# A change to a kernel

A Trainium2 kernel in Tile. Each change is traced through the code before it is run; then its result is given, and at the end why.

## The inputs

From the reference program:

~~~python
D_MODEL = 1024
BATCH = 1
SEQ = 512
DEPTH = 1
N_MEM = 256
D_FF = 2816
D_CONV = D_MODEL
CONV_WIDTH = 31
D_SGU = D_MODEL
SGU_GROUPS = 4
CHUNK = 128
X_HEADS = 4
X_HEAD_DIM = D_MODEL // X_HEADS
D_IN = 2 * D_CONV + 2 * D_SGU + 2 * D_MODEL
EPS_RMS = 1e-6
EPS_LN = 1e-5
kernel_name = "hybrid_conformer_gmlp_memxattn_block"
_drawn_inputs = setup_inputs
def setup_inputs(seed: int = 0) -> dict:
    key = jax.random.key(seed)
    ks = jax.random.split(key, 32)
    def dense(k, shape, fan_in):
        return jax.random.normal(k, shape, jnp.float32) * (fan_in ** -0.5)
    def gain(k, shape):
        return 1.0 + 0.02 * jax.random.normal(k, shape, jnp.float32)
    def small(k, shape):
        return 0.02 * jax.random.normal(k, shape, jnp.float32)
    L = DEPTH
    return {
        "x": jax.random.normal(ks[0], (BATCH, SEQ, D_MODEL), jnp.float32),
        "mem": jax.random.normal(ks[1], (BATCH, N_MEM, D_MODEL), jnp.float32),
        "ffn1_norm": gain(ks[2], (L, D_MODEL)),
        "ffn1_w_gu": dense(ks[3], (L, D_MODEL, 2 * D_FF), D_MODEL),
        "ffn1_w_down": dense(ks[4], (L, D_FF, D_MODEL), D_FF),
        "mix_norm": gain(ks[5], (L, D_MODEL)),
        "w_in": dense(ks[6], (L, D_MODEL, D_IN), D_MODEL),
        "b_in": small(ks[7], (L, D_IN)),
        "conv_w": dense(ks[8], (L, CONV_WIDTH, D_CONV), CONV_WIDTH),
        "conv_b": small(ks[9], (L, D_CONV)),
        "conv_ln_g": gain(ks[10], (L, D_CONV)),
        "conv_ln_b": small(ks[11], (L, D_CONV)),
        "w_a_out": dense(ks[12], (L, D_CONV, D_MODEL), D_CONV),
        "sgu_ln_g": gain(ks[13], (L, D_SGU)),
        "sgu_ln_b": small(ks[14], (L, D_SGU)),
        "sgu_w": dense(ks[15], (L, SGU_GROUPS, CHUNK, CHUNK), CHUNK),
        "sgu_b": gain(ks[16], (L, SGU_GROUPS, CHUNK)),
        "w_b_out": dense(ks[17], (L, D_SGU, D_MODEL), D_SGU),
        "w_out": dense(ks[18], (L, D_MODEL, D_MODEL), D_MODEL),
        "xattn_norm": gain(ks[19], (L, D_MODEL)),
        "mem_norm": gain(ks[20], (L, D_MODEL)),
        "w_q": dense(ks[21], (L, D_MODEL, D_MODEL), D_MODEL),
        "w_kv": dense(ks[22], (L, D_MODEL, 2 * D_MODEL), D_MODEL),
        "w_o": dense(ks[23], (L, D_MODEL, D_MODEL), D_MODEL),
        "ffn2_norm": gain(ks[24], (L, D_MODEL)),
        "ffn2_w_gu": dense(ks[25], (L, D_MODEL, 2 * D_FF), D_MODEL),
        "ffn2_w_down": dense(ks[26], (L, D_FF, D_MODEL), D_FF),
        "final_norm": gain(ks[27], (D_MODEL,)),
    }
def setup_inputs(seed=0):
    import zlib
    import numpy as np
    out = dict(_drawn_inputs(seed))
    spreads = {}
    factors = {'ffn1_norm': 6.219,
     'mix_norm': 4.545,
     'b_in': 4.824,
     'conv_b': 16.87,
     'conv_ln_g': 49.438,
     'conv_ln_b': 47.773,
     'sgu_ln_g': 21.979,
     'sgu_ln_b': 22.479,
     'sgu_b': 8.0,
     'xattn_norm': 8.0,
     'mem_norm': 8.0,
     'ffn2_norm': 24.282,
     'final_norm': 30.436}
    for name, (base, spread) in spreads.items():
        noise = np.random.default_rng([zlib.crc32(name.encode()), seed]).standard_normal(out[name].shape)
        drawn = base * np.exp(spread * noise) if base else spread * noise
        out[name] = __import__('jax').numpy.asarray(drawn.astype(out[name].dtype))
    for name, factor in factors.items():
        out[name] = (out[name] * factor).astype(out[name].dtype)
    return out
~~~

## The kernel

This version passes the check below. Parts that the changes do not touch are left out, as marked.

~~~python
import math
from collections import deque
from contextlib import ExitStack
import concourse.bass as bass
import concourse.tile as tile
from concourse import mybir
from concourse.masks import make_identity
from concourse._compat import with_exitstack
F32 = mybir.dt.float32
F32R = mybir.dt.float32r
AF = mybir.ActivationFunctionType
ALU = mybir.AluOpType
PSUM = bass.MemoryType.PSUM
P = 128
D = 1024
T = 512
NM = 256
DT = D // P
TT = T // P
MT = NM // P
DFF = 2816
FT = DFF // P
CW = 31
GROUPS = 4
GD = D // GROUPS
HEADS = 4
HD = D // HEADS
EPS_RMS = 1e-6
EPS_LN = 1e-5
HT2 = T // 2
NPL = 6
NPAIR = FT - NPL
CHUNKS = ((0, 2), (2, 4), (4, 6), (6, 8), (8, 11))
MM_US, SPLIT_US, OP_US = 0.65, 1.14, 0.66
VECS = [("ffn1_norm", 8), ("mix_norm", 8), ("xattn_norm", 8), ("mem_norm", 8), ("ffn2_norm", 8),
# ... lines 36 to 41 left out
NV = _o
VW = 416
@with_exitstack
def conformer_layer(ctx: ExitStack, tc: tile.TileContext, xT, memT, vecs, rows, w_gp1, w_gs1, w_dn1, w_in_f, w_in_t,
                    w_a, w_b, sgu_wT, w_out, w_q, w_k, w_v, w_o, w_gp2, w_gs2, w_dn2, outT):
    nc = tc.nc
    V, S, G, PE = nc.vector, nc.scalar, nc.gpsimd, nc.tensor
    const = ctx.enter_context(tc.tile_pool(name="const", bufs=1))
    per = ctx.enter_context(tc.tile_pool(name="per", bufs=1))
    ps = ctx.enter_context(tc.tile_pool(name="ps", bufs=6, space=PSUM))
    ps2 = ctx.enter_context(tc.tile_pool(name="ps2", bufs=2, space=PSUM))
    vec = const.tile([P, VW], F32, name="vec")
    h = const.tile([P, DT, T], F32, name="h")
    ident = const.tile([P, P], F32, name="ident")
    ones = const.tile([P, P], F32, name="ones")
    avg = const.tile([P, P], F32, name="avg")
    mhalf = vec[:, NV:NV + TT]
    make_identity(nc, ident)
    G.memset(ones, 1.0)
    G.memset(avg, 1.0 / D)
    G.memset(mhalf, -0.5)
    per.tile([P, 24], F32, name="fill")
    pool = {}
    evs = [7]
    def stage(stack, sizes, n_ev):
        for name in sizes:
            pool[name] = stack.enter_context(tc.tile_pool(name=name, bufs=1, reuse_waits="tile"))
        evs[0] = n_ev
    def col(name, i):
        return vec[:, VOFF[name] + i:VOFF[name] + i + 1]
    def ev(name, n=T, dt=F32):
        return pool["tmp"].tile([P, n], dt, tag="ev", name=name, bufs=evs[0])
    def wfetch(srcs, name):
        raw = pool["wpool"].tile([P, 1024], F32, tag="raw", name=name, bufs=4)
        n = 0
        for src in srcs:
            m = src.shape[1] * src.shape[2]
            nc.sync.dma_start(out=raw[:, n:n + m], in_=src.rearrange("p k c -> p (k c)"))
            n += m
        return raw[:, :n]
    def wsplit(raw, c, name):
        n = raw.shape[1]
        hi = pool["wpool"].tile([P, 1024], F32R, tag="whi", name=name + "h", bufs=3)[:, :n]
        lo = pool["wpool"].tile([P, 1024], F32R, tag="wlo", name=name + "l", bufs=3)[:, :n]
        S.copy(out=hi, in_=raw)
        V.tensor_tensor(out=lo, in0=raw, in1=hi.bitcast(F32), op=ALU.subtract)
        return hi.rearrange("p (k c) -> p k c", c=c), lo.rearrange("p (k c) -> p k c", c=c)
    def wload(src, name):
        return wsplit(wfetch([src], name), src.shape[2], name)
    def mm3(out, whi, wlo, ahi, alo, start, stop):
        PE.matmul(out, whi, ahi, start=start, stop=False)
        PE.matmul(out, whi, alo, start=False, stop=False)
        PE.matmul(out, wlo, ahi, start=False, stop=stop)
    soon, later = deque(), deque()
    room = [None]
    def spend(us):
        if room[0] is not None:
            room[0] = min(room[0], 4.0) - us
            while (soon or later) and room[0] > 0:
                steps = soon or later
                used = next(steps[0], None)
                if used is None:
                    steps.popleft()
                    continue
                room[0] -= used
                if steps is later and len(steps) > 1:
                    steps[0], steps[1] = steps[1], steps[0]
    def finish(steps):
        while steps:
            for _ in steps.popleft():
                pass
    def new_ps(name):
        return ps.tile([P, T], F32, tag="mm", name=name)
    def part(acc, wsrc, ahi, alo, k0, k1, name):
        nk = wsrc.shape[1]
        whi, wlo = wload(wsrc[:, k0:k1, :], f"{name}w{k0}")
        for k in range(k0, k1):
            mm3(acc, whi[:, k - k0, :], wlo[:, k - k0, :], ahi[k], alo[k], k == 0, k == nk - 1)
        spend(SPLIT_US - MM_US * (k1 - k0) * acc.shape[1] / T)
    def linear(wsrc, ahi, alo, name, n=T):
        nk = wsrc.shape[1]
        acc = new_ps(name)[:, :n]
        for k0 in range(0, nk, 8):
            part(acc, wsrc, ahi, alo, k0, min(nk, k0 + 8), name)
        return acc
    def linear_pair(wsrcs, ahi, alo, name):
        accs = [new_ps(f"{name}{i}") for i in range(2)]
        for k0 in range(0, DT, DT // 2):
            ks = slice(k0, k0 + DT // 2)
            whi, wlo = wsplit(wfetch([w[:, ks, :] for w in wsrcs], f"{name}w{k0}"), P, f"{name}w{k0}")
            for k in range(k0, k0 + DT // 2):
                for i in range(2):
                    c = i * DT // 2 + k - k0
                    mm3(accs[i], whi[:, c, :], wlo[:, c, :], ahi[k], alo[k], k == 0, k == DT - 1)
        return accs
    def linear_rows(wsrc, ahi, alo, ntok, name):
        nk = wsrc.shape[1]
        accs = [new_ps(f"{name}{t}") for t in range(ntok)]
        for k0 in range(0, nk, 2):
            whi, wlo = wload(wsrc[:, k0:k0 + 2, :], f"{name}w{k0}")
            for k in (k0, k0 + 1):
                for t in range(ntok):
                    a_h, a_l = ahi[k][:, t * P:(t + 1) * P], alo[k][:, t * P:(t + 1) * P]
                    PE.matmul(accs[t], a_h, whi[:, k - k0, :], start=k == 0, stop=False)
                    PE.matmul(accs[t], a_h, wlo[:, k - k0, :], start=False, stop=False)
                    PE.matmul(accs[t], a_l, whi[:, k - k0, :], start=False, stop=k == nk - 1)
            spend(SPLIT_US - MM_US * 2 * ntok)
        return accs
    def split(hi, lo, src):
        S.copy(out=hi, in_=src)
        V.tensor_tensor(out=lo, in0=src, in1=hi.bitcast(F32), op=ALU.subtract)
    def split_scaled(hi, lo, src, g):
        S.activation(hi, src, AF.Copy, scale=g)
        V.scalar_tensor_tensor(out=lo, in0=src, scalar=g, in1=hi.bitcast(F32), op0=ALU.mult, op1=ALU.subtract)
    def add_square(acc, src, first):
        if first:
            S.activation(acc, src, AF.Square)
        else:
            sq = ev("sq", acc.shape[1])
            S.activation(sq, src, AF.Square)
            V.tensor_tensor(out=acc, in0=acc, in1=sq, op=ALU.add)
    def pow_mhalf(ms, n, name):
        r = per.tile([P, TT], F32, tag="rcol", name=name, bufs=3)[:, :n]
        G.tensor_tensor(out=r, in0=ms, in1=mhalf[:, :n], op=ALU.pow)
        return r
    def rstat(accs, n, eps, name, copy=True):
        nt = n // P
        pc = ps2.tile([P, T], F32, tag="st", name=name + "c")[:, :nt]
        for t in range(nt):
            for i, acc in enumerate(accs):
                PE.matmul(pc[:, t:t + 1], acc[:, t * P:(t + 1) * P], avg[:, 0:1], start=i == 0, stop=i == len(accs) - 1)
        ms = per.tile([P, TT], F32, tag="ms", name=name + "m", bufs=2)[:, :nt]
        V.tensor_scalar(out=ms, in0=pc, scalar1=eps, scalar2=None, op0=ALU.add)
        rc = pow_mhalf(ms, nt, name + "r")
        dg = ev(name + "d", n)
        for t in range(nt):
            V.tensor_scalar(out=dg[:, t * P:(t + 1) * P], in0=ident, scalar1=rc[:, t:t + 1], scalar2=None, op0=ALU.mult)
        pb = ps2.tile([P, T], F32, tag="st", name=name + "b")[:, :n]
        PE.matmul(pb, ones, dg, start=True, stop=True)
        if not copy:
            return rc, pb
        rb = per.tile([P, n], F32, tag=f"rb{n}", name=name + "rb", bufs=1)
        S.copy(out=rb, in_=pb)
        return rc, rb
    def new_acc(name):
        return per.tile([P, T], F32, tag="acc", name=name, bufs=1)
    def slot(name, dt=F32):
        return pool["big"].tile([P, T], dt, tag="s", name=name, bufs=50)
    def pair(name):
        return slot(name + "h", F32R), slot(name + "l", F32R)
    def add_half(m, pd, ts=slice(0, T)):
        V.scalar_tensor_tensor(out=h[:, m, ts], in0=pd, scalar=0.5, in1=h[:, m, ts], op0=ALU.mult, op1=ALU.add)
    FFN_POOLS = ("xops", "wp", "wt", "wr", "wtt", "fp", "tmp")
    def raw2(name):
        return pool["wr"].tile([P, 2048], F32, tag="r", name=name, bufs=2)
    def tt(name):
        return pool["wtt"].tile([P, 1024], F32R, tag="t", name=name, bufs=8)
    def pt6(name, dt=F32R):
        return pool["wp"].tile([P, 1536], dt, tag="p", name=name, bufs=4)
    def t8(name):
        return pool["wt"].tile([P, 2048], F32, tag="t", name=name, bufs=1)
    def f4(name):
        return pool["fp"].tile([P, 2, T], F32R, tag="f", name=name, bufs=6)
    def b128(t):
        return t.rearrange("p (k c) -> p k c", c=P)
    def plain_x():
        his = [f4(f"xh{i}") for i in range(4)]
        los = [pt6(f"xl{i}") for i in range(3)]
        return [his[k // 2][:, k % 2, :] for k in range(DT)], [los[k // 3][:, k % 3 * T:(k % 3 + 1) * T] for k in range(DT)]
    def plain_split(raw, name, src=None):
        hi, lo = tt(name + "h"), tt(name + "l")
        if src is None:
            split(hi, lo, raw)
        else:
            S.copy(out=hi, in_=raw)
            S.activation(lo, raw, AF.Copy, scale=-1.0)
            G.dma_start(out=lo, in_=src, accum_op=ALU.add)
        return b128(hi), b128(lo)
    def plain_mm(accs, w, xh, xl, kh, ks, gu=(0, 1)):
        whi, wlo = w
        for i in gu:
            for k in ks:
                kk = kh * 4 + k
                mm3(accs[i], whi[:, i * 4 + k, :], wlo[:, i * 4 + k, :], xh[kk], xl[kk], kk == 0, kk == DT - 1)
    def plain_up(w_gp, j, xh, xl, by_dma):
        raw = raw2(f"pw{j}")
        nc.sync.dma_start(out=raw, in_=w_gp[j])
        accs = [new_ps(f"pl{j}{i}") for i in range(2)]
        for kh in range(2):
            s = slice(kh * 1024, (kh + 1) * 1024)
            w = plain_split(raw[:, s], f"pw{j}{kh}", w_gp[j][:, s] if by_dma else None)
            plain_mm(accs, w, xh, xl, kh, range(4))
        return accs
    def plain_f(accs, rb, fd, i):
        pg, pu = accs
        g1 = ev("g1")
        u1 = ev("u1")
        if rb is not None:
            V.tensor_tensor(out=g1, in0=pg, in1=rb, op=ALU.mult)
            S.activation(g1, g1, AF.Silu)
            V.tensor_tensor(out=u1, in0=pu, in1=rb, op=ALU.mult)
            V.tensor_tensor(out=u1, in0=g1, in1=u1, op=ALU.mult)
        else:
            S.activation(g1, pg, AF.Silu)
            V.tensor_tensor(out=u1, in0=pu, in1=g1, op=ALU.mult)
        split(fd[0][:, i, :], fd[1][:, i, :], u1)
    OPS = ("a11", "a21", "a12", "a22", "m7", "m6", "m5", "m3")
    def normed(g, rb, tf, pf):
        x, src = [], []
        for i in range(4):
            if i < 2:
                la, lb = tf[:, i * 1024:i * 1024 + T], tf[:, i * 1024 + T:(i + 1) * 1024]
            elif i == 2:
                la, lb = pf[:, :T], pf[:, T:1024]
            else:
                la, lb = pf[:, 1024:], ev("lb")
            for t, k in ((la, 2 * i), (lb, 2 * i + 1)):
                V.scalar_tensor_tensor(out=t, in0=h[:, k, :], scalar=col(g, k), in1=rb, op0=ALU.mult, op1=ALU.mult)
            hi, lo = (pool["xops"].tile([P, 8 * HT2], F32R, tag="x", name=f"x{c}{i}", bufs=8) for c in "hl")
            if i < 3:
                lab = tf[:, i * 1024:(i + 1) * 1024] if i < 2 else pf[:, :1024]
                split(hi[:, :1024], lo[:, :1024], lab)
            else:
                split(hi[:, :T], lo[:, :T], la)
                split(hi[:, T:1024], lo[:, T:1024], lb)
            x.append((hi, lo))
            src.append((la, lb))
        return x, src
    def operands(x, src):
        out = []
        for (hi, lo), (la, lb) in zip(x, src):
            a11, a21, a12, a22 = la[:, :HT2], la[:, HT2:], lb[:, :HT2], lb[:, HT2:]
            ma, mb = ev("ma"), ev("mb")
            m7, m6, s1, r = ma[:, :HT2], ma[:, HT2:], mb[:, :HT2], mb[:, HT2:]
            V.tensor_tensor(out=m7, in0=a11, in1=a21, op=ALU.subtract)
            V.tensor_tensor(out=s1, in0=a21, in1=a22, op=ALU.subtract)
            V.tensor_tensor(out=m6, in0=s1, in1=a11, op=ALU.subtract)
            V.tensor_tensor(out=r, in0=a12, in1=m6, op=ALU.add)
            split(hi[:, 4 * HT2:6 * HT2], lo[:, 4 * HT2:6 * HT2], ma)
            nh, nl = hi[:, 6 * HT2:], lo[:, 6 * HT2:]
            S.activation(nh, mb, AF.Copy, scale=-1.0)
            V.scalar_tensor_tensor(out=nl, in0=mb, scalar=-1.0, in1=nh.bitcast(F32), op0=ALU.mult, op1=ALU.subtract)
            out.append({n: (hi[:, c * HT2:(c + 1) * HT2], lo[:, c * HT2:(c + 1) * HT2]) for c, n in enumerate(OPS)})
        return out
    def strassen_w(src, name):
        raw = raw2(name)
        nc.sync.dma_start(out=raw, in_=src)
        ph, pl = pt6(name + "ph"), pt6(name + "pl")
        n = 1536
        S.copy(out=ph, in_=raw[:, :n])
# ... lines 292 to 310 left out
        return out
    def prod(bank, w, x, nm, start):
        wn, xn = nm
        whi, wlo = w[wn]
        for i in range(4):
            ahi, alo = x[i][xn]
            PE.matmul(bank, whi[:, i, :], ahi, start=start and i == 0, stop=False, skip_group_check=True)
            PE.matmul(bank, whi[:, i, :], alo, start=False, stop=False, skip_group_check=True)
            PE.matmul(bank, wlo[:, i, :], ahi, start=False, stop=i == 3, skip_group_check=True)
    def strassen_double(srcs, x, name):
        bx, by, bv, bz = (new_ps(name + c) for c in "xyvz")
        a, b, v, z = (ev(name + "s" + c) for c in "abvz")
        for i, src in enumerate(srcs):
# ... lines 324 to 335 left out
        S.copy(out=z, in_=bz)
# ... lines 337 to 341 left out
    def double_f(srcs, x, fd, name):
        c11, c21, n12, n22 = strassen_double(srcs, x, name)
        for half, (u, g) in enumerate(((c11, n12), (c21, n22))):
            S.activation(g, g, AF.Silu, scale=-1.0)
            V.tensor_tensor(out=u, in0=u, in1=g, op=ALU.mult)
            s = slice(half * HT2, (half + 1) * HT2)
            u3 = u.rearrange("p (i t) -> p i t", i=2)
            split(fd[0][:, :, s], fd[1][:, :, s], u3)
    def new_f(d):
        return f4(f"fh{d}"), f4(f"fl{d}")
    def down_w(w_dn, q, c0, c1, name):
        nk = (c1 - c0) * 2
        per_block = 1024 // (nk * P)
        raw = raw2(name)[:, :2 * nk * P]
# ... lines 356 to 365 left out
    def down_mm(out, w, fds, ks, ts=slice(0, T)):
        nk = 2 * len(fds)
        for k in ks:
            fh, fl = fds[k // 2]
            mm3(out, w[0][:, k, :], w[1][:, k, :], fh[:, k % 2, ts], fl[:, k % 2, ts], k == 0, k == nk - 1)
    def down(w_dn, ci, fs, done, last=None):
        c0, c1 = CHUNKS[ci]
        fds = [fs[d] for d in range(c0, c1)]
        nk = 2 * (c1 - c0)
        for q in range(DT // 2):
            w = down_w(w_dn, q, c0, c1, f"dn{ci}{q}")
            if last is not None and q == DT // 2 - 1:
                pd = new_ps(f"d{ci}{2 * q}")
                down_mm(pd, w[0], fds, range(nk))
                add_half(2 * q, pd)
                done(2 * q)
                last(w[1], fds, nk)
                continue
            pds = [new_ps(f"d{ci}{2 * q + i}") for i in range(2)]
            for ks in (range(0, nk - 2), range(nk - 2, nk)):
                for i in range(2):
                    down_mm(pds[i], w[i], fds, ks)
            for i in range(2):
                add_half(2 * q + i, pds[i])
                done(2 * q + i)
    def ffn(firsts, g, acc, nm, w_gp, w_gs, w_dn, done, last=None):
        tf, pf = t8("xf"), pt6("xg", F32)
        _, rb = rstat([acc], T, EPS_RMS, nm)
        x, src = normed(g, rb, tf, pf)
        xh, xl = ([x[k // 2][c][:, k % 2 * T:(k % 2 + 1) * T] for k in range(DT)] for c in range(2))
        fs = {0: new_f(0)}
        for j in range(2):
            plain_f(firsts[j], rb, fs[0], j)
        for j in range(2, NPL):
            if j % 2 == 0:
                fs[j // 2] = new_f(j // 2)
            plain_f(plain_up(w_gp, j, xh, xl, True), None, fs[j // 2], j % 2)
            if j == 2:
                ops = operands(x, src)
        after = {2: 0, 4: 1, 6: 2, 8: 3}
        if NPL // 2 - 1 in after:
            down(w_dn, after[NPL // 2 - 1], fs, lambda m: None)
        for d in range(NPL // 2, FT // 2):
            fs[d] = new_f(d)
            j = 2 * d - NPL
            double_f([w_gs[j], w_gs[j + 1]], ops, fs[d], f"s{d}")
            if d in after:
                down(w_dn, after[d], fs, lambda m: None)
        down(w_dn, len(CHUNKS) - 1, fs, done, last)
    with ExitStack() as stack:
        stage(stack, FFN_POOLS, 7)
        HF = DT // 2
        xh, xl = plain_x()
        raws = [raw2(f"first{j}") for j in range(2)]
        for k in range(DT):
            nc.sync.dma_start(out=h[:, k, :], in_=xT[:, k, :])
            if k == 0:
                nc.sync.dma_start(out=vec[:, :NV], in_=vecs)
            if k % 2 == 0:
                j, kh = k // 2 % 2, k // HF
                s = slice(kh * 1024, (kh + 1) * 1024)
                nc.sync.dma_start(out=raws[j][:, s], in_=w_gp1[j][:, s])
        firsts = [[new_ps(f"f{j}{i}") for i in range(2)] for j in range(2)]
        ws = {}
        for k in range(DT):
            split_scaled(xh[k], xl[k], h[:, k, :], col("ffn1_norm", k))
            kh, kk = k // HF, k % HF
            if kk < 2:
                ws[kk] = plain_split(raws[kk][:, kh * 1024:(kh + 1) * 1024], f"fw{kk}{kh}")
            if kk == 0:
                continue
            for j in range(2):
                plain_mm(firsts[j], ws[j], xh, xl, kh, (0, 1) if kk == 1 else (kk,))
        acc = new_acc("acc0")
        for k in range(DT):
            add_square(acc, h[:, k, :], k == 0)
        accs = [acc]
        def done1(m):
            if m == 0:
                accs[0] = new_acc("acc1")
            add_square(accs[0], h[:, m, :], m == 0)
        ffn(firsts, "ffn1_norm", acc, "n1", w_gp1, w_gs1, w_dn1, done1)
        acc = accs[0]
    middle = ctx.enter_context(ExitStack())
    stage(middle, ("wpool", "xp", "big", "tmp"), 5)
    xhi = pool["xp"].tile([P, DT, T], F32R, name="xhi")
    xlo = pool["xp"].tile([P, DT, T], F32R, name="xlo")
    xh = [xhi[:, k, :] for k in range(DT)]
    xl = [xlo[:, k, :] for k in range(DT)]
    def split_x(m, g):
        split_scaled(xhi[:, m, :], xlo[:, m, :], h[:, m, :], col(g, m))
    def prep(m, g, acc):
        split_x(m, g)
        add_square(acc, h[:, m, :], m == 0)
    mh, ml = [], []
    macc = per.tile([P, NM], F32, tag="macc", name="macc", bufs=1)
    def mem_operands(k0):
        raw = wfetch([memT[:, k0:k0 + HF, :]], f"mem{k0}")
        for k in range(HF):
            if k % 2 == 0:
                hi, lo = pair(f"m{k0 + k}")
            c = slice(k % 2 * NM, (k % 2 + 1) * NM)
            m = raw[:, k * NM:(k + 1) * NM]
            split_scaled(hi[:, c], lo[:, c], m, col("mem_norm", k0 + k))
            add_square(macc, m, k0 + k == 0)
            mh.append(hi[:, c])
            ml.append(lo[:, c])
    for k0 in range(0, DT, HF):
        mem_operands(k0)
    mrc, mrb = rstat([macc], NM, EPS_RMS, "nm")
    kts = []
    def key(m):
        if m % 2 == 0:
            kts.append(slot(f"kt{m}"))
        pk = linear(w_k[m], mh, ml, f"pk{m}", n=NM)
        V.tensor_tensor(out=kts[-1][:, m % 2 * NM:(m % 2 + 1) * NM], in0=pk, in1=mrb, op=ALU.mult)
        spend(OP_US / 2)
    for m in range(6):
        key(m)
        if m == 1:
            _, rb = rstat([acc], T, EPS_RMS, "n2")
            for k in range(DT):
                t = ev("xn")
                V.scalar_tensor_tensor(out=t, in0=h[:, k, :], scalar=col("mix_norm", k), in1=rb, op0=ALU.mult,
                                       op1=ALU.mult)
                split(xh[k], xl[k], t)
    csum = slot("csum")
    aps, cv, done = [], {}, []
    def conv(i):
        c = slot(f"cv{i}")
        cv[i] = c
        for back in range(CW):
            o, w = c[:, back:], col("conv_w", i * CW + CW - 1 - back)
            if back == 0:
                S.activation(o, aps[i], AF.Identity, scale=w, bias=col("conv_b", i))
            else:
                V.scalar_tensor_tensor(out=o, in0=aps[i][:, :T - back], scalar=w, in1=o, op0=ALU.mult, op1=ALU.add)
                yield OP_US
        done.append(c)
        if len(done) > 1:
            V.tensor_tensor(out=csum, in0=done[0] if len(done) == 2 else csum, in1=c, op=ALU.add)
        yield OP_US
    room[0] = 0
    for i in range(DT):
        pv = linear(w_in_f[i], xh, xl, f"av{i}")
        pg = linear(w_in_f[DT + i], xh, xl, f"ag{i}")
        g1 = ev("ag1")
        S.activation(g1, pg, AF.Sigmoid, bias=col("b_in", 8 + i))
        ap = slot(f"ap{i}")
        V.scalar_tensor_tensor(out=ap, in0=pv, scalar=col("b_in", i), in1=g1, op0=ALU.add, op1=ALU.mult)
        aps.append(ap)
        spend(OP_US)
        later.append(conv(i))
    wsr = slot("wsr")
    nc.gpsimd.dma_start(out=wsr, in_=sgu_wT.rearrange("s g t -> s (g t)"))
    wsr3 = wsr.rearrange("s (g t) -> s g t", g=GROUPS)
    G.affine_select(out=wsr3, in_=wsr3, compare_op=ALU.is_ge, fill=0.0, base=0, pattern=[[0, GROUPS], [1, P]],
                    channel_multiplier=-1)
    wsh, wsl = pair("ws")
    split(wsh, wsl, wsr)
    def row(i, half, name):
        t = slot(name)
        nc.gpsimd.dma_start(out=t, in_=rows[i:i + 1, half * T:(half + 1) * T].partition_broadcast(P))
        return t
    def token_major(which):
        out = [[None, None] for _ in range(TT)]
        for half in range(2):
            br = row(which, half, f"br{which}{half}")
            accs = linear_rows(w_in_t[2 * which + half], xh, xl, TT, f"r{which}{half}")
            for t in range(TT):
                o = slot(f"uv{which}{half}{t}")
                V.tensor_tensor(out=o, in0=accs[t], in1=br, op=ALU.add)
                S.activation(o, o, AF.Gelu_apprx_tanh)
                out[t][half] = o
            spend(TT * OP_US)
        return out
    vb = token_major(1)
    gr = [row(2, i, f"gr{i}") for i in range(2)]
    bb = [row(3, i, f"bb{i}") for i in range(2)]
    def norm_v():
        for t in range(TT):
            st = pool["tmp"].tile([P, 2, 6], F32, tag="st6", name="st", bufs=2)
            for half in range(2):
                V.bn_stats(out=st[:, half, :], in_=vb[t][half])
                yield OP_US
            mv = pool["tmp"].tile([P, 2], F32, tag="mv", name="mv", bufs=2)
            V.bn_aggr(out=mv, in_=st)
            va = pool["tmp"].tile([P, 1], F32, tag="va", name="va", bufs=2)
            V.tensor_scalar(out=va, in0=mv[:, 1:2], scalar1=EPS_LN, scalar2=None, op0=ALU.add)
            rs = pow_mhalf(va, 1, "rs")
            for half in range(2):
                V.scalar_tensor_tensor(out=vb[t][half], in0=vb[t][half], scalar=mv[:, 0:1], in1=gr[half],
                                       op0=ALU.subtract, op1=ALU.mult)
                yield OP_US
            for half in range(2):
                V.scalar_tensor_tensor(out=vb[t][half], in0=vb[t][half], scalar=rs, in1=bb[half], op0=ALU.mult,
                                       op1=ALU.add)
                yield OP_US
    soon.append(norm_v())
    ub = token_major(0)
    def split_v(half, t):
        vh, vl = pair("v")
        split(vh, vl, vb[t][half])
        spend(OP_US)
        return vh, vl
    def mix(half, t, vh, vl):
        pm = new_ps("pm")
        for g2 in range(2):
            gs = slice(g2 * GD, (g2 + 1) * GD)
            ws = slice((2 * half + g2) * P, (2 * half + g2 + 1) * P)
            mm3(pm[:, gs], wsh[:, ws], wsl[:, ws], vh[:, gs], vl[:, gs], True, True)
        for g2 in range(2):
            gs = slice(g2 * GD, (g2 + 1) * GD)
            V.scalar_tensor_tensor(out=ub[t][half][:, gs], in0=pm[:, gs], scalar=col("sgu_b", 2 * half + g2),
                                   in1=ub[t][half][:, gs], op0=ALU.add, op1=ALU.mult)
        spend(OP_US)
    obh, obl = [], []
    def transposed_u(k):
        pt = ps2.tile([P, T], F32, tag="st", name="pt")
        for t in range(TT):
            PE.transpose(pt[:, t * P:(t + 1) * P], ub[t][k // 4][:, (k % 4) * P:(k % 4 + 1) * P], ident)
        hi, lo = pair(f"ob{k}")
        split(hi, lo, pt)
        obh.append(hi)
        obl.append(lo)
        spend(OP_US)
    vts = [[None, None], [None, None]]
    def value(half):
        accs = linear_rows(w_v[half], mh, ml, MT, f"pv{half}")
        for t in range(MT):
            vts[t][half] = slot(f"vt{half}{t}")
            S.activation(vts[t][half], accs[t], AF.Copy, scale=mrc[:, t:t + 1])
    finish(soon)
    nv = split_v(0, 0)
    sgb = {}
    def gate_b(m):
        pg = linear(w_in_f[3 * DT + m], xh, xl, f"gb{m}")
        sgb[m] = slot(f"sgb{m}")
        S.activation(sgb[m], pg, AF.Sigmoid, bias=col("b_in", 24 + m))
    rest = [lambda m=m: key(m) for m in range(6, DT)] + [lambda m=m: gate_b(m) for m in range(DT - 2)]
    for m in range(DT):
        if m < len(rest):
            rest[m]()
        v = nv
# ... lines 610 to 618 left out
    for m in range(DT):
        py = linear(w_b[m], obh, obl, f"yb{m}")
        V.tensor_tensor(out=sgb[m], in0=py, in1=sgb[m], op=ALU.mult)
        spend(OP_US)
    def gate_a(m):
        pg = linear(w_in_f[2 * DT + m], xh, xl, f"ga{m}")
        g1 = slot(f"sga{m}")
        S.activation(g1, pg, AF.Sigmoid, bias=col("b_in", 16 + m))
        return g1
    finish(later)
    room[0] = None
    pmean = ps2.tile([P, T], F32, tag="st", name="pmean")
    PE.matmul(pmean, avg, csum, start=True, stop=True)
    mean = ev("mean")
    S.copy(out=mean, in_=pmean)
    csq = new_acc("csq")
    for i in range(DT):
        V.tensor_tensor(out=cv[i], in0=cv[i], in1=mean, op=ALU.subtract)
        add_square(csq, cv[i], i == 0)
    _, rln = rstat([csq], T, EPS_LN, "nc")
    sga = [gate_a(m) for m in range(DT)]
    for half in range(2):
        value(half)
    aah, aal = [], []
    for i in range(DT):
        V.tensor_tensor(out=cv[i], in0=cv[i], in1=rln, op=ALU.mult)
        y = ev("lny")
        S.activation(y, cv[i], AF.Identity, scale=col("conv_ln_g", i), bias=col("conv_ln_b", i))
        sg = ev("lns")
        S.activation(sg, y, AF.Sigmoid)
        V.tensor_tensor(out=y, in0=y, in1=sg, op=ALU.mult)
        hi, lo = pair(f"aa{i}")
        split(hi, lo, y)
        aah.append(hi)
        aal.append(lo)
    mgh, mgl = [], []
    py01 = linear_pair([w_a[0], w_a[1]], aah, aal, "ya")
    for m in range(DT):
        py = py01[m] if m < 2 else linear(w_a[m], aah, aal, f"ya{m}")
        g1 = ev("ga1")
        V.tensor_tensor(out=g1, in0=py, in1=sga[m], op=ALU.mult)
        V.tensor_tensor(out=g1, in0=g1, in1=sgb[m], op=ALU.add)
        hi, lo = pair(f"mg{m}")
        split(hi, lo, g1)
        mgh.append(hi)
        mgl.append(lo)
    for m in range(DT):
        po = linear(w_out[m], mgh, mgl, f"o{m}")
        if m == 0:
            acc = new_acc("acc2")
        V.tensor_tensor(out=h[:, m, :], in0=po, in1=h[:, m, :], op=ALU.add)
        prep(m, "xattn_norm", acc)
    rc, rb = rstat([acc], T, EPS_RMS, "n3")
    acc = new_acc("acc3")
    oh, ol = [], []
    scale = 1.0 / math.sqrt(HD)
    HT = HD // P
    kh, kl = [], []
    for i in range(DT // 2):
        hi, lo = pair(f"k{i}")
        split(hi, lo, kts[i])
        for c in (slice(0, NM), slice(NM, 2 * NM)):
            kh.append(hi[:, c])
            kl.append(lo[:, c])
    vh, vl = [[None, None], [None, None]], [[None, None], [None, None]]
    for half in range(2):
        for t in range(MT):
            vh[t][half], vl[t][half] = pair(f"vm{half}{t}")
            split(vh[t][half], vl[t][half], vts[t][half])
    def query(i):
        pq = linear(w_q[i], xh, xl, f"pq{i}")
        t = ev("qt")
        V.tensor_tensor(out=t, in0=pq, in1=rb, op=ALU.mult)
        hi, lo = pair(f"q{i}")
        split(hi, lo, t)
        return hi, lo
    def softmax(hd):
        out = []
        for t2 in range(0, TT, 2):
            sc = ps2.tile([P, 2, NM], F32, tag="st", name="sc")
            for u in range(2):
                ts = slice((t2 + u) * P, (t2 + u + 1) * P)
                for i in range(HT):
                    k = hd * HT + i
                    mm3(sc[:, u, :], q[k][0][:, ts], q[k][1][:, ts], kh[k], kl[k], i == 0, i == HT - 1)
            mx = pool["tmp"].tile([P, 4, 2], F32, tag="mx", name="mx", bufs=4)
            V.reduce_max(out=mx[:, 0, :], in_=sc, axis=mybir.AxisListType.X)
            V.tensor_scalar(out=mx[:, 1, :], in0=mx[:, 0, :], scalar1=-scale, scalar2=None, op0=ALU.mult)
            pr = slot("pr")
            for u in range(2):
                S.activation(pr[:, u * NM:(u + 1) * NM], sc[:, u, :], AF.Exp, scale=scale, bias=mx[:, 1, u:u + 1],
                             accum_out=mx[:, 2, u:u + 1])
            V.reciprocal(out=mx[:, 3, :], in_=mx[:, 2, :])
            for u in range(2):
                e = pr[:, u * NM:(u + 1) * NM]
                V.tensor_scalar(out=e, in0=e, scalar1=mx[:, 3, u:u + 1], scalar2=None, op0=ALU.mult)
                out.append(e)
        return out
    def transposed(pr):
        out = []
        for j in range(MT):
            pt = ps2.tile([P, T], F32, tag="st", name="ptt")
            for t in range(TT):
                PE.transpose(pt[:, t * P:(t + 1) * P], pr[t][:, j * P:(j + 1) * P], ident)
            hi, lo = pair("p")
            split(hi, lo, pt)
            out.append((hi, lo))
        return out
    def weighted(hd, p):
        for i in range(HT):
            k = hd * HT + i
            po = new_ps("po")
            kc = slice(k % 4 * P, (k % 4 + 1) * P)
            for j in range(MT):
                mm3(po, vh[j][k // 4][:, kc], vl[j][k // 4][:, kc], p[j][0], p[j][1], j == 0, j == MT - 1)
            hi, lo = pair(f"oo{k}")
            split(hi, lo, po)
            oh.append(hi)
            ol.append(lo)
    po = [None] * DT
    def attn_out(m, k0, k1):
        if k0 == 0:
            po[m] = new_ps(f"wo{m}")
        part(po[m], w_o[m], oh, ol, k0, k1, f"wo{m}")
        if k1 == DT:
            V.tensor_tensor(out=h[:, m, :], in0=po[m], in1=h[:, m, :], op=ALU.add)
            add_square(acc, h[:, m, :], m == 0)
    q = {}
    def fill(i):
        if i < DT:
            q[i] = query(i)
        elif i == DT:
            attn_out(0, 0, 4)
        else:
            attn_out(i - DT, 0, 6)
    for i in range(3):
        fill(i)
    for hd in range(HEADS):
        pr = softmax(hd)
        fill(2 * hd + 3)
        p = transposed(pr)
        fill(2 * hd + 4)
        weighted(hd, p)
    attn_out(0, 4, 6)
    attn_out(3, 0, 6)
    attn_out(0, 6, 8)
    for m in range(1, 4):
        attn_out(m, 6, 8)
    for m in range(4, DT):
        attn_out(m, 0, 8)
    _, rb = rstat([acc], T, EPS_RMS, "n4")
    middle.close()
    with ExitStack() as stack:
        stage(stack, FFN_POOLS, 7)
        xh, xl = plain_x()
        for k in range(DT):
            split_scaled(xh[k], xl[k], h[:, k, :], col("ffn2_norm", k))
        firsts = [plain_up(w_gp2, j, xh, xl, False) for j in range(2)]
        accs = [acc]
        def done2(m):
            if m == 0:
                accs[0] = new_acc("acc4")
            add_square(accs[0], h[:, m, :], m == 0)
            S.activation(h[:, m, :], h[:, m, :], AF.Copy, scale=col("final_norm", m))
        def last2(w, fds, nk):
            m = DT - 1
            for i in range(2):
# ... lines 786 to 790 left out
                S.activation(sq, h[:, m, ts], AF.Square)
                _, pb = rstat([accs[0][:, ts], sq], HT2, EPS_RMS, f"nf{i}", copy=False)
                S.activation(h[:, m, ts], h[:, m, ts], AF.Copy, scale=col("final_norm", m))
                for m0, m1 in ((0, 3), (3, 6), (6, DT)):
                    V.tensor_tensor(out=h[:, m0:m1, ts], in0=h[:, m0:m1, ts],
                                    in1=pb.unsqueeze(1).to_broadcast([P, m1 - m0, HT2]), op=ALU.mult)
                    nc.sync.dma_start(out=outT[:, m0:m1, ts], in_=h[:, m0:m1, ts])
        ffn(firsts, "ffn2_norm", acc, "n4", w_gp2, w_gs2, w_dn2, done2, last2)
def kernel(**inputs):
    import numpy as np
    import concourse.bacc as bacc
    from concourse.bass_utils import run_bass_kernel_spmd
    a = {k: np.asarray(v) for k, v in inputs.items()}
    def feat(v, n):
        return v.reshape(n, P).T
    def cols(w):
        k, n = w.shape
        return np.ascontiguousarray(w.reshape(k // P, P, n // P, P).transpose(2, 1, 0, 3))
    def wide(w):
        k, n = w.shape
        return np.ascontiguousarray(w.reshape(k // P, P, n // T, T).transpose(2, 1, 0, 3))
    def col_tiles(w):
        k, n = w.shape
        return w.reshape(k // P, P, n // P, P).transpose(1, 0, 2, 3)
    def plain_pairs(w):
        t = col_tiles(w)
        return np.ascontiguousarray(np.stack([
            np.stack([t[:, kh * 4:kh * 4 + 4, n] for kh in range(2) for n in (j, FT + j)], axis=1)
            .reshape(P, 2048) for j in range(NPL)]))
    def strassen_pairs(w):
        t = col_tiles(w)
        return np.ascontiguousarray(np.stack([
            np.stack([t[:, 0::2, FT + j], t[:, 1::2, FT + j], t[:, 1::2, j], t[:, 0::2, j]], axis=1).reshape(P, 2048)
            for j in range(NPL, FT)]))
    def down_pairs(w):
        t = col_tiles(w)
        return np.ascontiguousarray(np.stack([
            np.concatenate([t[:, 2 * c0:2 * c1, n].reshape(P, -1) for c0, c1 in CHUNKS for n in (2 * q, 2 * q + 1)], axis=1)
            for q in range(DT // 2)]))
    def tokT(x):
        n = x.shape[0]
        return np.ascontiguousarray(x.reshape(n, DT, P).transpose(2, 1, 0))
# ... lines 833 to 861 left out
    args = [nc.dram_tensor(n, v.shape, F32, kind="ExternalInput").ap() for n, v in arrays.items()]
    out = nc.dram_tensor("outT", [P, DT, T], F32, kind="ExternalOutput").ap()
# ... lines 864 to 869 left out
~~~

## The check

Each version is built for the chip and then run in the instruction-level simulator with its race detector on. The run must end, and the outputs must be finite and agree with the reference within bounds. A version can fail by a data race, a semaphore race, a deadlock, NaN or inf, wrong values, a read of memory that it has not written, or a refusal by the build. The simulator fills memory that was never written with NaN and refuses most reads of bytes that still belong to an earlier tile. Tile gives a tile its slot at its first write; tiles of one tag take their slots in the order in which the code first writes them, while other ready work may be reordered; a deadlock over slots is found when the kernel is built.

## Change 1, to the kernel above

~~~diff
--- before.py
+++ after.py
@@ -164,7 +164,7 @@
         r = per.tile([P, TT], F32, tag="rcol", name=name, bufs=3)[:, :n]
         G.tensor_tensor(out=r, in0=ms, in1=mhalf[:, :n], op=ALU.pow)
         return r
-    def rstat(accs, n, eps, name, copy=True):
+    def rstat_cols(accs, n, eps, name):
         nt = n // P
         pc = ps2.tile([P, T], F32, tag="st", name=name + "c")[:, :nt]
         for t in range(nt):
@@ -176,22 +176,28 @@
         dg = ev(name + "d", n)
         for t in range(nt):
             V.tensor_scalar(out=dg[:, t * P:(t + 1) * P], in0=ident, scalar1=rc[:, t:t + 1], scalar2=None, op0=ALU.mult)
+        return rc, dg
+    def rstat_rows(dg, n, name, copy=True):
         pb = ps2.tile([P, T], F32, tag="st", name=name + "b")[:, :n]
         PE.matmul(pb, ones, dg, start=True, stop=True)
         if not copy:
-            return rc, pb
+            return pb
         rb = per.tile([P, n], F32, tag=f"rb{n}", name=name + "rb", bufs=1)
         S.copy(out=rb, in_=pb)
-        return rc, rb
+        return rb
+    def rstat(accs, n, eps, name, copy=True):
+        rc, dg = rstat_cols(accs, n, eps, name)
+        return rc, rstat_rows(dg, n, name, copy)
     def new_acc(name):
         return per.tile([P, T], F32, tag="acc", name=name, bufs=1)
-    def slot(name, dt=F32):
-        return pool["big"].tile([P, T], dt, tag="s", name=name, bufs=50)
-    def pair(name):
-        return slot(name + "h", F32R), slot(name + "l", F32R)
+    SLOTS = {"big": 26, "late": 16, "mp": 8}
+    def slot(name, dt=F32, of="big"):
+        return pool[of].tile([P, T], dt, tag="s", name=name, bufs=SLOTS[of])
+    def pair(name, of="big"):
+        return slot(name + "h", F32R, of), slot(name + "l", F32R, of)
     def add_half(m, pd, ts=slice(0, T)):
         V.scalar_tensor_tensor(out=h[:, m, ts], in0=pd, scalar=0.5, in1=h[:, m, ts], op0=ALU.mult, op1=ALU.add)
-    FFN_POOLS = ("xops", "wp", "wt", "wr", "wtt", "fp", "tmp")
+    FFN_POOLS = ("xops", "wt", "wp", "wr", "wtt", "fp", "tmp")
     def raw2(name):
         return pool["wr"].tile([P, 2048], F32, tag="r", name=name, bufs=2)
     def tt(name):
@@ -223,7 +229,7 @@
             for k in ks:
                 kk = kh * 4 + k
                 mm3(accs[i], whi[:, i * 4 + k, :], wlo[:, i * 4 + k, :], xh[kk], xl[kk], kk == 0, kk == DT - 1)
-    def plain_up(w_gp, j, xh, xl, by_dma):
+    def plain_up(w_gp, j, xh, xl, by_dma, between=None):
         raw = raw2(f"pw{j}")
         nc.sync.dma_start(out=raw, in_=w_gp[j])
         accs = [new_ps(f"pl{j}{i}") for i in range(2)]
@@ -231,6 +237,8 @@
             s = slice(kh * 1024, (kh + 1) * 1024)
             w = plain_split(raw[:, s], f"pw{j}{kh}", w_gp[j][:, s] if by_dma else None)
             plain_mm(accs, w, xh, xl, kh, range(4))
+            if kh == 0 and between is not None:
+                between()
         return accs
     def plain_f(accs, rb, fd, i):
         pg, pu = accs
@@ -388,20 +396,21 @@
             for i in range(2):
                 add_half(2 * q + i, pds[i])
                 done(2 * q + i)
-    def ffn(firsts, g, acc, nm, w_gp, w_gs, w_dn, done, last=None):
+    def ffn(firsts, g, rb, w_gp, w_gs, w_dn, done, last=None):
         tf, pf = t8("xf"), pt6("xg", F32)
-        _, rb = rstat([acc], T, EPS_RMS, nm)
         x, src = normed(g, rb, tf, pf)
         xh, xl = ([x[k // 2][c][:, k % 2 * T:(k % 2 + 1) * T] for k in range(DT)] for c in range(2))
-        fs = {0: new_f(0)}
-        for j in range(2):
-            plain_f(firsts[j], rb, fs[0], j)
-        for j in range(2, NPL):
+        fs = {}
+        ops = None
+        for j in range(NPL):
             if j % 2 == 0:
                 fs[j // 2] = new_f(j // 2)
+            if j < len(firsts):
+                plain_f(firsts[j], rb, fs[j // 2], j % 2)
+                continue
+            if ops is None:
+                ops = operands(x, src)
             plain_f(plain_up(w_gp, j, xh, xl, True), None, fs[j // 2], j % 2)
-            if j == 2:
-                ops = operands(x, src)
         after = {2: 0, 4: 1, 6: 2, 8: 3}
         if NPL // 2 - 1 in after:
             down(w_dn, after[NPL // 2 - 1], fs, lambda m: None)
@@ -427,27 +436,33 @@
                 nc.sync.dma_start(out=raws[j][:, s], in_=w_gp1[j][:, s])
         firsts = [[new_ps(f"f{j}{i}") for i in range(2)] for j in range(2)]
         ws = {}
+        acc = new_acc("acc0")
         for k in range(DT):
             split_scaled(xh[k], xl[k], h[:, k, :], col("ffn1_norm", k))
+            if k < DT - 1:
+                add_square(acc, h[:, k, :], k == 0)
             kh, kk = k // HF, k % HF
             if kk < 2:
                 ws[kk] = plain_split(raws[kk][:, kh * 1024:(kh + 1) * 1024], f"fw{kk}{kh}")
             if kk == 0:
                 continue
+            if k == DT - 2:
+                add_square(acc, h[:, k + 1, :], False)
+                dg = rstat_cols([acc], T, EPS_RMS, "n1")[1]
             for j in range(2):
                 plain_mm(firsts[j], ws[j], xh, xl, kh, (0, 1) if kk == 1 else (kk,))
-        acc = new_acc("acc0")
-        for k in range(DT):
-            add_square(acc, h[:, k, :], k == 0)
+                if k == DT - 1 and j == 0:
+                    rb = rstat_rows(dg, T, "n1")
+        firsts.append(plain_up(w_gp1, 2, xh, xl, True))
         accs = [acc]
         def done1(m):
             if m == 0:
                 accs[0] = new_acc("acc1")
             add_square(accs[0], h[:, m, :], m == 0)
-        ffn(firsts, "ffn1_norm", acc, "n1", w_gp1, w_gs1, w_dn1, done1)
+        ffn(firsts, "ffn1_norm", rb, w_gp1, w_gs1, w_dn1, done1)
         acc = accs[0]
     middle = ctx.enter_context(ExitStack())
-    stage(middle, ("wpool", "xp", "big", "tmp"), 5)
+    stage(middle, ("wpool", "late", "mp", "xp", "big", "tmp"), 5)
     xhi = pool["xp"].tile([P, DT, T], F32R, name="xhi")
     xlo = pool["xp"].tile([P, DT, T], F32R, name="xlo")
     xh = [xhi[:, k, :] for k in range(DT)]
@@ -463,7 +478,7 @@
         raw = wfetch([memT[:, k0:k0 + HF, :]], f"mem{k0}")
         for k in range(HF):
             if k % 2 == 0:
-                hi, lo = pair(f"m{k0 + k}")
+                hi, lo = pair(f"m{k0 + k}", "mp")
             c = slice(k % 2 * NM, (k % 2 + 1) * NM)
             m = raw[:, k * NM:(k + 1) * NM]
             split_scaled(hi[:, c], lo[:, c], m, col("mem_norm", k0 + k))
@@ -600,7 +615,7 @@
     sgb = {}
     def gate_b(m):
         pg = linear(w_in_f[3 * DT + m], xh, xl, f"gb{m}")
-        sgb[m] = slot(f"sgb{m}")
+        sgb[m] = slot(f"sgb{m}", of="late")
         S.activation(sgb[m], pg, AF.Sigmoid, bias=col("b_in", 24 + m))
     rest = [lambda m=m: key(m) for m in range(6, DT)] + [lambda m=m: gate_b(m) for m in range(DT - 2)]
     for m in range(DT):
@@ -622,7 +637,7 @@
         spend(OP_US)
     def gate_a(m):
         pg = linear(w_in_f[2 * DT + m], xh, xl, f"ga{m}")
-        g1 = slot(f"sga{m}")
+        g1 = slot(f"sga{m}", of="late")
         S.activation(g1, pg, AF.Sigmoid, bias=col("b_in", 16 + m))
         return g1
     finish(later)
@@ -731,7 +746,7 @@
             kc = slice(k % 4 * P, (k % 4 + 1) * P)
             for j in range(MT):
                 mm3(po, vh[j][k // 4][:, kc], vl[j][k // 4][:, kc], p[j][0], p[j][1], j == 0, j == MT - 1)
-            hi, lo = pair(f"oo{k}")
+            hi, lo = pair(f"oo{k}", "late")
             split(hi, lo, po)
             oh.append(hi)
             ol.append(lo)
@@ -766,14 +781,16 @@
         attn_out(m, 6, 8)
     for m in range(4, DT):
         attn_out(m, 0, 8)
-    _, rb = rstat([acc], T, EPS_RMS, "n4")
     middle.close()
     with ExitStack() as stack:
         stage(stack, FFN_POOLS, 7)
         xh, xl = plain_x()
         for k in range(DT):
             split_scaled(xh[k], xl[k], h[:, k, :], col("ffn2_norm", k))
-        firsts = [plain_up(w_gp2, j, xh, xl, False) for j in range(2)]
+        stat = []
+        firsts = [plain_up(w_gp2, 0, xh, xl, False, lambda: stat.append(rstat_cols([acc], T, EPS_RMS, "n4")[1]))]
+        firsts.append(plain_up(w_gp2, 1, xh, xl, False, lambda: stat.append(rstat_rows(stat[0], T, "n4"))))
+        rb = stat[1]
         accs = [acc]
         def done2(m):
             if m == 0:
@@ -795,7 +812,7 @@
                     V.tensor_tensor(out=h[:, m0:m1, ts], in0=h[:, m0:m1, ts],
                                     in1=pb.unsqueeze(1).to_broadcast([P, m1 - m0, HT2]), op=ALU.mult)
                     nc.sync.dma_start(out=outT[:, m0:m1, ts], in_=h[:, m0:m1, ts])
-        ffn(firsts, "ffn2_norm", acc, "n4", w_gp2, w_gs2, w_dn2, done2, last2)
+        ffn(firsts, "ffn2_norm", rb, w_gp2, w_gs2, w_dn2, done2, last2)
 def kernel(**inputs):
     import numpy as np
     import concourse.bacc as bacc
~~~

### Trace

1. The diff, hunk by hunk.
   - `rstat` becomes `rstat_cols` (PSUM tag "st", tags "ms", "rcol", one "ev") plus `rstat_rows` (tag "st", tag "rb512" or "rb256"). A wrapper keeps the old name.
   - `slot` and `pair` take a pool: `SLOTS = {"big": 26, "late": 16, "mp": 8}` replaces 50 slots in "big".
   - `FFN_POOLS` swaps "wt" and "wp".
   - `plain_up` gains `between`, called after its first half.
   - `ffn` takes `rb`; it accepts a variable number of `firsts` and calls `operands` before the first remaining `plain_up`.
   - First FFN: squares and the statistic move into the `k` loop, and a third first pair is added.
   - Middle: pools "late" and "mp" are opened; the memory pairs go to "mp"; `sgb`, `sga` and `oo` go to "late".
   - Second FFN: the n4 statistic moves inside the two `plain_up` calls.

2. Split of `rstat`. The order pc, ms, rc, dg, pb, rb is kept. `dg` is written by the `V.tensor_scalar` loop before `PE.matmul(pb, ones, dg, ...)`. The wrapper returns `(rc, rb)` or `(rc, pb)`, as `last2` and `mrc, mrb` expect. The operand kinds are unchanged: PE writes PSUM, and V and S read it. GpSimd touches only `ms`, `mhalf` and `r` in SBUF, consistent with its lack of PSUM access.

3. First FFN loop, k = 0 to 7. `add_square` runs at k = 0..6 with `first` at k = 0. At k = 6 = DT-2, kk = 2, so the `continue` is not taken; square 7 is added and `rstat_cols` runs. That is eight squares, each once. `h[:, 7, :]` is loaded by a DMA traced earlier, so Tile's dependency covers the read. At k = 7, j = 0, `rb` is made. Could `rb` be unset? No, k = 7 always reaches that line.

4. PSUM for the third pair. `firsts` holds 4 banks of tag "mm", and `plain_up(w_gp1, 2, ...)` takes 2 more, making 6 = bufs. The next tile of that tag comes at j = 3, after `plain_f(firsts[0])` through `plain_f(firsts[2])`, whose reads free them. Tag "st" has its own 2 banks, so the statistic is not starved.

5. SBUF tags of the FFN. "f" has 6: four `xh` tiles plus `new_f(0)` fill it. `new_f(1)` needs two, freed when the matmuls on `xh` end; those belong to `firsts`, already traced. "p" has 4: three `xl` and `xg`. "x" has 8, exactly the four hi/lo pairs of `normed`. In `operands`, `src` refers to `tf`, `pf` and `lb`, still live. `lb` is one "ev" of 7, held until `operands`. In the first FFN, `plain_f` on three pairs comes before `operands`, as before the change, taking g1 and u1 in turn; g1 is released by the multiply into u1 and u1 through `split`, so "ev" keeps moving. This part raises no finding. `strassen_w`, `strassen_double` and `down_w` are partly left out, but they are not edited.

6. "mp": `mem_operands` makes a pair at k = 0 and 2 for k0 = 0 and k0 = 4, which is 4 pairs or 8 tiles, equal to 8 slots. "late": 8 `sgb` and 8 `sga` make 16; the 16 `oo` tiles come after `sgb` and `sga` are read by the w_a loop. The sum 26 + 16 + 8 = 50 keeps the old bytes. Lines 610 to 618 are left out; since `gate_b` covers six `m` in `rest`, any others presumably sit there, and nothing below rests on them.

7. "big", 26 slots of tag "s": does everything that must be live together fit? Tiles in the code's writing order:
   - `key(0..5)`: `kts.append(slot(...))` at even m gives kt0, kt2, kt4, so 3. Their last reader is `split(hi, lo, kts[i])` in the attention part.
   - `ap0..ap7` and `cv0..cv7`: an unstarted conv holds its `ap`, a running one holds `ap` and `cv`, a finished one holds `cv` (read until the `lny` loop). That is never fewer than 8 once the `w_in_f` loop has ended, and 10 with two running.
   - `csum`: 1, first written when a second conv completes and read by `pmean`.
   - `wsh`, `wsl`: 2, read by `mix`. `wsr` is freed by its split.
   - `vb`: `token_major(1)` makes 2 halves x 4 tokens = 8.
   - `gr` 2 and `bb` 2, freed when `norm_v` ends.
   - `ub`: `token_major(0)` makes another 8, plus one `br` at a time.

8. Is `csum` surely placed by then? Each full `linear` gives 5.2 - 1.14 = 4.06 us. Per i that is about 7.5 us after `spend(OP_US)`, or 11 taps. After eight i (convs queue from the end of i = 0) about 86 taps have been traced; conv 0 starts alone and conv 1 has to share its last steps with conv 2, so the second conv ends at about tap 79. So `csum` is written before `vb`. The finding does not need it, as step 11 shows.

9. At `bb`: 3 + 1 + 10 + 2 + 8 + 2 (`gr`) = 26, and `bb` wants 2 more. Could that alone block? The running convs' taps write into `cv` tiles that already have slots, so they may be moved ahead and free two `ap` tiles. That gives 24 + 2 = 26, which just passes. This place can resolve.

10. At `ub`: `norm_v` needs no new "big" slot and can run to its end, freeing `gr` and `bb`. Then 3 + 1 + 8 + 2 + 8 = 22 remain. `br` takes the 23rd and `uv000`, `uv001`, `uv002` take 24 to 26. The fourth tile `uv003` has no slot. `br` is read by the add that writes `uv003`, so it cannot be released first.

11. Which release could give it one?
   - `vb`: its last reader is `split_v`, which first writes `pair("v")`. `nv = split_v(0, 0)` comes after `ub = token_major(0)`, and tiles of one tag are first written in code order. So no `vb` tile leaves before all of `ub` has slots.
   - `wsh`, `wsl`: read by `mix`, which needs the "v" pair and writes `ub`.
   - kt0, kt2, kt4: read after the w_out loop.
   - `ap` of an unstarted conv: its conv must first write a `cv`, itself a tile of this tag, so the eight stay eight.
   - `cv`, `csum`: read after `finish(later)`, by `pmean` and the loops after it; `csum` is complete only when every conv has run, and each conv not yet started must first write a `cv` of this tag, in code order after the first half of `ub`.

   None is free. Completing `ub` needs 3 + 8 + 2 + 8 + 8 = 29 slots without `csum` and `br`, and 30 with `csum`, against 26.

12. Does the 50-slot version fit the same count? There it was 30 + `br` + 8 memory tiles plus running convs, about 41, below 50. At that point the 16 "late" slots stand empty, since `sgb` starts only in the following loop. The partition by pool took them away from `ub`.

13. Remaining places. In the w_a loop, 16 `aa` + 4 kt + 4 vt = 24 leaves one `mg` pair; the other products could wait in 5 "ev" and 6 PSUM tiles until `aa` is released, so that place is tight but not certain to block. In the second FFN, `stat[0]` is appended during the first `plain_up` and `stat[1]` during the second, both before `rb = stat[1]`; `ev` resolves to the new "tmp" pool and `acc` lives in "per". That closes.

14. Weighing: the data flow of the statistics and the FFN holds. The slot cycle in "big" at the `ub` tiles does not depend on engine timing, because the needed set exceeds 26 under the tag's order. The forecast is that the build finds a deadlock over slots before any simulation.

Verdict before the run: it deadlocks (chance of passing: 6 in 100).

### Result

The version deadlocked.

~~~text
DeadlockException: Deadlock detected!
Tile uv003_4781 (needed by I-4782, InstTensorTensor from kernel.py::552) is waiting for a slot of tag 's' of pool 'big' (bufs=26); all of that tag's slots are held by ap5_4108, ap6_4185, ap7_4265, br00_4604, csum_3645, cv0_3743, cv1_3830, cv2_3989, cv3_4256, cv4_4421, kt0_3400, kt2_3515, kt4_3580, uv000_4772, uv001_4775, uv002_4778, uv100_4425, uv101_4428, uv102_4431, uv103_4434, uv110_4584, uv111_4587, uv112_4590, uv113_4593, wsh_4270, wsl_4271.
Tile gb2w0h_5146 (needed by I-5148, InstTensorCopy from kernel.py::86) is waiting for a slot of tag 'whi' of pool 'wpool' (bufs=3); all of that tag's slots are held by gb0w0h_5049, gb1w0h_5096, pk7w0h_5004.
Tile gb6w0_5373 (needed by I-5374, InstDMACopy from kernel.py::79) is waiting for a slot of tag 'raw' of pool 'wpool' (bufs=4); all of that tag's slots are held by gb2w0_5144, gb3w0_5203, gb4w0_5261, gb5w0_5319.
If the tiles on a line above must be live at the same time, raise bufs= for their tag or give some of them another tag.
  line 881, in kernel: with tile.TileContext(nc, schedule_with_timeline_sim=True) as tc:
~~~

## Trying a fix

Steps 10 and 11 found this. `uv003` waits on 26 held slots: 3 `kt`, `csum`, 5 `cv`, 3 `ap`, 2 `ws`, 8 `uv1`, `br00` and 3 `uv00`. The repair must house `ub`, then the 16 `ob` tiles, without enlarging the 50-slot total; "late" stands empty there.

~~~diff
--- before.py
+++ after.py
@@ -549,5 +549,5 @@
             accs = linear_rows(w_in_t[2 * which + half], xh, xl, TT, f"r{which}{half}")
             for t in range(TT):
-                o = slot(f"uv{which}{half}{t}")
+                o = slot(f"uv{which}{half}{t}", of="big" if which else "late")
                 V.tensor_tensor(out=o, in0=accs[t], in1=br, op=ALU.add)
                 S.activation(o, o, AF.Gelu_apprx_tanh)
@@ -600,5 +600,5 @@
         for t in range(TT):
             PE.transpose(pt[:, t * P:(t + 1) * P], ub[t][k // 4][:, (k % 4) * P:(k % 4 + 1) * P], ident)
-        hi, lo = pair(f"ob{k}")
+        hi, lo = pair(f"ob{k}", "late" if k in (4, 5) else "big")
         split(hi, lo, pt)
         obh.append(hi)
@@ -674,5 +674,5 @@
         V.tensor_tensor(out=g1, in0=py, in1=sga[m], op=ALU.mult)
         V.tensor_tensor(out=g1, in0=g1, in1=sgb[m], op=ALU.add)
-        hi, lo = pair(f"mg{m}")
+        hi, lo = pair(f"mg{m}", "mp" if m < 4 else "late")
         split(hi, lo, g1)
         mgh.append(hi)
~~~

"late" holds 8 `ub` and 8 `sgb`; `ob4` and `ob5` take four slots of the first `ub` half. "big" then holds 4 `kt`, `csum`, 8 conv tiles and 12 `ob`, 25 of 26. `mg` uses the spent memory slots, then those of `sga` and `sgb`. Attention reaches exactly 26. Pool bytes stay equal. The main risk is the order of `transposed_u` and the last `gate_b` calls, likely but left out, plus the tight counts. Chance of passing: 80 in 100.

The patched version passed the check.

The run confirms that the three moves clear the build and the simulator's checks; the patched version was not run on a chip. The patch cures the fault for the check and keeps all three pools and their 50 slots. "late" and "mp" are no longer reserved for the tiles that the change gave them. The `ob` and `mg` hunks were not tested alone. The forecast of the `transposed_u` order guessed at left-out lines.

## Why change 1 failed

A slot of one pool cannot serve a tile of another, and `SLOTS = {"big": 26, "late": 16, "mp": 8}` divided what had been shared. Tiles of one tag are first written in code order, so a release that has to wait for a later first write of the tag cannot serve an earlier one. The rule comes from the check's text. Before the change one pool of 50 slots protected these lines.

The same rule reaches `ob`, which the trace did not count: with `ub` moved alone, 16 `ob`, 4 kt, csum and 8 conv tiles would need 29 of 26 slots before the `w_b` loop.

On a chip. The build stops while the instructions are being ordered, so no program exists and nothing reaches a chip.

The trace in hindsight. Steps 10 and 11 decided it, and the message confirms both. Step 8's conclusion that csum has its slot by then is borne out: csum is among the holders. cv3 and cv4 are held without ap3 and ap4, which fits step 9's claim that the running convs can finish and free their `ap` tiles. Step 13's tight place in the w_a loop was not run with `mg` in "big": the patched version moves `mg` to "mp" and "late". Step 13's list of remaining places left out the `ob` tiles. Step 6's remark on `gate_b` rested on left-out lines, and the finding did not use it.

To carry over. When one slot pool is divided into several with the same total, recount for each new pool the tiles that must be live together at its fullest point, in code order of first writes, since empty slots in a sibling pool no longer help.
